# A change to a kernel

A Trainium2 kernel in Tile for eight cores. Each change is traced through the code before it is run; then its result is given, and at the end why.

## The inputs

From the reference program:

~~~python
D_MODEL = 1024
BATCH = 1
SEQ = 1024
DEPTH = 2
HEAD_DIM = 64
N_A_LAYERS = DEPTH // 2
N_B_LAYERS = DEPTH - N_A_LAYERS
MEM_LEN = 256
MEM_HEADS = 4
MEM_W = MEM_HEADS * HEAD_DIM
CONV_W = D_MODEL - MEM_W
CONV_K = 31
NSA_HEADS = (D_MODEL - MEM_W) // HEAD_DIM
NSA_W = NSA_HEADS * HEAD_DIM
NSA_KV_GROUPS = 2
HEADS_PER_GROUP = NSA_HEADS // NSA_KV_GROUPS
CMP_L = 32
CMP_STRIDE = 16
CMP_HID = 256
SEL_L = 64
N_SEL = 16
WIN = 512
Q_BLOCK = 128
D_FF = 4 * D_MODEL
KV_W = 6 * NSA_KV_GROUPS * HEAD_DIM
A_IN_W = 2 * CONV_W + MEM_W
B_IN_W = NSA_W + MEM_W + 3 * NSA_HEADS
kernel_name = 'yoco_conformer_nsa_hybrid'
~~~

The reference program's inputs, by name, type and shape, before any split over the cores:

~~~text
x: bfloat16 [1, 1024, 1024]
mem: bfloat16 [1, 256, 1024]
norm_mix_g: bfloat16 [2, 1024]
norm_mlp_g: bfloat16 [2, 1024]
mem_norm_g: bfloat16 [1024]
w_mem_kv: bfloat16 [2, 1024, 512]
mem_q_norm_g: bfloat16 [2, 64]
mem_k_norm_g: bfloat16 [2, 64]
w_out: bfloat16 [2, 1024, 1024]
w_mlp_in: bfloat16 [2, 1024, 4096]
w_mlp_out: bfloat16 [2, 4096, 1024]
a_w_in: bfloat16 [1, 1024, 1792]
a_b_glu: bfloat16 [1, 1536]
a_dw: bfloat16 [1, 31, 768]
a_dw_b: bfloat16 [1, 768]
a_ln_g: bfloat16 [1, 768]
a_ln_b: bfloat16 [1, 768]
b_w_in: bfloat16 [1, 1024, 1060]
b_gate_b: bfloat16 [1, 36]
b_q_norm_g: bfloat16 [1, 64]
kv_norm_g: bfloat16 [1024]
w_kv: bfloat16 [1024, 768]
k_norm_g: bfloat16 [3, 64]
cmp_pe_k: bfloat16 [32, 64]
cmp_pe_v: bfloat16 [32, 64]
cmp_w1_k: bfloat16 [2048, 256]
cmp_w2_k: bfloat16 [256, 64]
cmp_w1_v: bfloat16 [2048, 256]
cmp_w2_v: bfloat16 [256, 64]
~~~

## The kernel

This version passes the check below. Parts that the changes do not touch are left out, as marked.

~~~python
import numpy as np
import ml_dtypes
from concourse import mybir
import concourse.bass as bass
F32 = mybir.dt.float32
BF = mybir.dt.bfloat16
F16 = mybir.dt.float16
I32 = mybir.dt.int32
AF = mybir.ActivationFunctionType
ALU = mybir.AluOpType
AX = mybir.AxisListType
ALL = [list(range(8))]
NEG = -1.0e30
# ... lines 14 to 16 left out
def _tables():
# ... lines 18 to 23 left out
    cm = np.where((n[None, :] * 16 + 31 <= t[:, None]) & (n[None, :] < 63), 0.0, NEG)
    cm = cm.reshape(8, 128, 64)
    cmt = np.zeros((8, 128, 128))
    cmt[:, :64, :] = cm.transpose(0, 2, 1)
    percore = np.concatenate([cm, cmt], axis=2)
# ... lines 29 to 31 left out
    static_bf = np.concatenate(
        [np.eye(128), causal.T, far.T, causal, far, np.ones((128, 128))], axis=1
    ).astype(bf)
    static_h = np.concatenate([np.eye(128), np.ones((128, 128)), par.reshape(128, 128)], axis=1).astype(np.float16)
# ... lines 36 to 42 left out
def kernel(tc, ins, outs):
    nc = tc.nc
    V, S, G, T = nc.vector, nc.scalar, nc.gpsimd, nc.tensor
# ... lines 46 to 53 left out
    with es:
        cp = es.enter_context(tc.sbuf_pool(name="cp", bufs=1))
        wk = es.enter_context(tc.sbuf_pool(name="wk", bufs=1))
        pp = es.enter_context(tc.psum_pool(name="pp", bufs=1))
        def big(shape=(128, 2, 512), dt=F32, name="pbig"):
            return pp.tile(list(shape), dt, tag="big", bufs=2, name=name)
        def small(shape=(128, 512), dt=F32, name="psm"):
            return pp.tile(list(shape), dt, tag="sm", bufs=3, name=name)
        def outp(shape=(128, 6, 65), dt=F32, name="po"):
            return pp.tile(list(shape), dt, tag="po", bufs=1, name=name)
        def slot(shape, dt, name):
            return cp.tile(list(shape), dt, tag="r8", bufs=13, name=name)
        def ring(shape, name):
            return slot(shape, BF, name)
        pid = nc.sync.partition_id()
        E = mybir.EngineType
        es.enter_context(tc.manual_schedule(engines={E.PE, E.Activation, E.DVE, E.Pool, E.SP}))
        def drain(*gens):
            for g in gens:
                for _ in g:
                    pass
        def weave(main, side, rate):
            acc = 0.0
            for _ in main:
                acc += rate
                while acc >= 1.0:
                    acc -= 1.0
# ... lines 81 to 83 left out
        dw_rows = wk.tile([31, 768], BF, tag="q16", name="dw_rows")
# ... lines 85 to 98 left out
        gb = {}
        def load_g(name, ap):
            t = cp.tile([128, 1024], BF, tag="gb", bufs=2, name="g_" + name)
            dma(out=t[:], in_=ap.partition_broadcast(128))
            gb[name] = t
# ... lines 104 to 120 left out
        dma(out=g_rows[32:33, :], in_=ins["k_norm_g"][1:3, :].rearrange("a d -> (a d)").unsqueeze(0))
# ... lines 122 to 128 left out
        awq = cp.tile([128, 8, 256], BF, tag="r4", bufs=3, name="awq")
        dma(out=awq[:], in_=a_w[:, :, 1536:1792])
        memx = cp.tile([128, 2, 1024], BF, tag="r4", bufs=3, name="memx")
# ... lines 132 to 149 left out
        def touch(w):
            if gate[0] is not None:
                G.tensor_copy(w[0:1, 0, 0:1], gate[0])
# ... lines 153 to 181 left out
        def rsqrt(dst, src, eps):
            p, n = src.shape
            ve = wk.tile([128, 16], F32, tag="ve", bufs=2, name="ve")
            V.tensor_scalar(out=ve[0:p, 0:n], in0=src, scalar1=eps, scalar2=None, op0=ALU.add)
            G.tensor_tensor(out=dst, in0=ve[0:p, 0:n], in1=mhalf[0:p, :].to_broadcast([p, n]), op=ALU.pow)
        def sumsq(src, dst):
            p, n = src.shape
            jk = wk.tile([128, 1024], BF, tag="junk", bufs=2, name="jk")
            S.activation(jk[0:p, 0:n], src, AF.Square, scale=0.03125, accum_out=dst)
        def rms_of(ss):
            rs = wk.tile([128, 1], F32, tag="rs", bufs=4, name="rs")
            rsqrt(rs[0 : ss.shape[0], :], ss, 1e-6)
            return rs
        def sum_tile(n=1):
            return wk.tile([128, 4], F32, tag="ss", bufs=4, name="ss")
        def norm_split(src, rs, g, low, between=None):
            h32 = cp.tile([128, 1024], F32, tag="xres", bufs=2, name="h32")
            V.scalar_tensor_tensor(out=h32[:], in0=src, scalar=rs[:, :], in1=g[:, :], op0=ALU.mult, op1=ALU.mult)
            hi = wk.tile([128, 1024], F16, tag="h16", bufs=2, name="hi")
            S.copy(hi[:], h32[:])
            if between is not None:
# ... lines 203 to 206 left out
        def headnorm(src3, nh, gap, out3, out_lo=None, sq=None, split=False):
            fold = len(src3.shape) == 4
            view = (lambda t: t.rearrange("p (a b) d -> p a b d", a=src3.shape[1])) if fold else (lambda t: t)
            if sq is None:
                sq = wk.tile([128, 4, 64], F32, tag="hsq", bufs=2, name="hsq")
            S.activation(view(sq[:, 0:nh, :]), src3, AF.Square, scale=0.125)
            ss = wk.tile([128, 16], F32, tag="hss", bufs=2, name="hss")
            V.tensor_reduce(out=ss[:, 0:nh], in_=sq[:, 0:nh, :], axis=AX.X, op=ALU.add)
            rs = wk.tile([128, 16], F32, tag="hrs", bufs=3, name="hrs")
            if split:
                yield
            rsqrt(rs[:, 0:nh], ss[:, 0:nh], 1e-6)
            yield
            rb = rs[:, 0:nh].unsqueeze(2).to_broadcast([128, nh, 64])
            if gap is None and out_lo is None:
                V.tensor_tensor(out=(out3 if len(out3.shape) == len(src3.shape) else view(out3)), in0=src3, in1=view(rb), op=ALU.mult)
                yield
                return
            tmp = wk.tile([128, 4, 64], F32, tag="htmp", bufs=2, name="htmp")
            V.tensor_tensor(out=tmp[:, 0:nh, :], in0=src3, in1=rb, op=ALU.mult)
            if gap is not None:
                gbc = gap.unsqueeze(1).to_broadcast([128, nh, 64])
                dst = out3 if out_lo is None else tmp[:, 0:nh, :]
                V.tensor_tensor(out=dst, in0=tmp[:, 0:nh, :], in1=gbc, op=ALU.mult)
            if out_lo is not None:
                V.tensor_copy(out3, tmp[:, 0:nh, :])
                V.tensor_tensor(out=out_lo, in0=tmp[:, 0:nh, :], in1=out3, op=ALU.subtract)
            yield
        def normed(xin, rs):
            xn = wk.tile([128, 1024], F16, tag="h16", bufs=2, name="xn")
            V.tensor_scalar(out=xn[:, 0:512], in0=xin[:, 0:512], scalar1=rs[:], scalar2=None, op0=ALU.mult)
            S.activation(xn[:, 512:1024], xin[:, 512:1024], AF.Copy, scale=rs[:])
            pts = []
            for b in range(2):
                pt = small([128, 4, 128], F16, "ptn")
# ... lines 242 to 245 left out
        def with_gain(pts, dst, gc):
            V.tensor_tensor(out=dst[:, 0:4, :], in0=pts[0][:], in1=gc[:, 0:4].unsqueeze(2).to_broadcast([128, 4, 128]), op=ALU.mult)
            for k in range(4):
                S.activation(dst[:, 4 + k, :], pts[1][:, k, :], AF.Copy, scale=gc[:, 4 + k : 5 + k])
        def transpose8(h, p):
            pt = small([128, 8, 128], F16, "ptr")
# ... lines 252 to 262 left out
        G.memset(qth[64:128, :, :], 0.0)
        G.memset(km0[64:128, :, :], 0.0)
        G.memset(km0[64:65, :, :], 1.0)
        G.memset(vm0[:, :, :, 64:65], 1.0)
        dwt = small([128, 6, 32], BF, "dwt")
# ... lines 268 to 270 left out
        V.tensor_scalar(out=dwT[:], in0=dwt[:, :, 0:31], scalar1=0.5, scalar2=None, op0=ALU.mult)
        def build(j, eng, n):
            dg = dgs[j]
            for k0 in range(0, 31, n):
                m = min(n, 31 - k0)
                if eng is S:
                    for k in range(k0, k0 + m):
                        S.activation(dg[:, k, :], idb, AF.Copy, scale=dwT[:, j, k : k + 1])
                else:
                    eng.tensor_tensor(
                        out=dg[:, k0 : k0 + m, :],
                        in0=idb.unsqueeze(1).to_broadcast([128, m, 128]),
                        in1=dwT[:, j, k0 : k0 + m].unsqueeze(2).to_broadcast([128, m, 128]),
                        op=ALU.mult,
                    )
                yield
        bd = [build(0, V, 8), build(1, V, 8), build(2, S, 4), build(3, G, 8), build(4, G, 8), build(5, V, 8)]
# ... lines 288 to 296 left out
        h_m, h_ml = norm_split(xm[:], rs_m, gb["mix0"], G)
        h_h = wk.tile([128, 1024], F16, tag="h16", bufs=2, name="h_h")
        V.scalar_tensor_tensor(out=h_h[0:32, :], in0=xh[:], scalar=rs_h[0:32, :], in1=gb["mix0"][0:32, :], op0=ALU.mult, op1=ALU.mult)
        hT = cp.tile([128, 8, 160], F16, tag="hTt", bufs=2, name="hT")
        hTl = cp.tile([128, 8, 128], F16, tag="hTt", bufs=2, name="hTl")
        pt = transpose8(h_m, 128)
        V.tensor_copy(hT[:, 0:4, 32:160], pt[:, 0:4, :])
        S.copy(hT[:, 4:8, 32:160], pt[:, 4:8, :])
# ... lines 305 to 308 left out
        drain(bd[0])
        next(bd[3])
        next(bd[3])
        pvt = small([128, 256], BF, "pvt")
# ... lines 313 to 322 left out
        V.tensor_scalar(out=gk[:, 0:1], in0=gk[:, 0:1], scalar1=gk[:, 1:2], scalar2=0.125, op0=ALU.mult, op1=ALU.mult)
        for i in (2, 4):
            V.tensor_scalar(out=gk[0:64, i : i + 1], in0=gk[0:64, i : i + 1], scalar1=gk[0:64, i + 1 : i + 2], scalar2=0.125, op0=ALU.mult, op1=ALU.mult)
        bgh = cp.tile([128, 6], F32, name="bgh")
        V.tensor_scalar(out=bgh[:], in0=pv[:, 6:12], scalar1=0.5, scalar2=None, op0=ALU.mult)
        lnp = cp.tile([128, 12], F32, name="lnp")
        V.tensor_scalar(out=lnp[:], in0=pv[:, 18:30], scalar1=0.5, scalar2=None, op0=ALU.mult)
        mixT = cp.tile([128, 8, 128], F16, tag="mixT", name="mixT0")
        gm = cp.tile([128, 1, 64], F32, name="gm")
        V.tensor_tensor(out=gm[:], in0=gh[:, 0:1, :], in1=gh[:, 1:2, :], op=ALU.mult)
        V.tensor_scalar(out=gm[:], in0=gm[:], scalar1=0.125, scalar2=None, op0=ALU.mult)
# ... lines 334 to 337 left out
        def proj(j):
            ub = small([128, 2, 160], F32, "ub")
# ... lines 340 to 345 left out
            S.activation(th[:], ub[:, 1, :], AF.Tanh, bias=bgh[:, j : j + 1], scale=0.5)
            V.scalar_tensor_tensor(out=vT[:, j, :], in0=th[:], scalar=1.0, in1=ua[:], op0=ALU.add, op1=ALU.mult)
            V.tensor_scalar(out=vT[:, j, 0:32], in0=vT[:, j, 0:32], scalar1=fl[:, 0:1], scalar2=None, op0=ALU.mult)
# ... lines 349 to 354 left out
        def mem_query():
# ... lines 356 to 359 left out
            drain(hn)
            yield
            pqt = small([128, 4, 128], F16, "pqt0")
# ... lines 363 to 367 left out
            S.copy(qth[0:64, :, :], pqt[0:64, :, :])
            yield
        memT = cp.tile([128, 8, 256], F16, tag="r4", bufs=3, name="memT")
        memTl = cp.tile([128, 8, 256], F16, tag="r4", bufs=3, name="memTl")
# ... lines 372 to 379 left out
        S.copy(hTl[:], pt[:])
        pair = [norm_split(memx[:, a, :], rs_a[a], gb["mem"], V if a else G, bd[1] if a else None) for a in range(2)]
        warm(4)
        pq = outp([128, 256], F32, "pq")
# ... lines 384 to 388 left out
        for i, dst in enumerate((memT, memTl)):
            for a in range(2):
                pt = transpose8(pair[a][i], 128)
                V.tensor_copy(dst[:, 0:4, a * 128 : (a + 1) * 128], pt[:, 0:4, :])
                S.copy(dst[:, 4:8, a * 128 : (a + 1) * 128], pt[:, 4:8, :])
# ... lines 394 to 399 left out
        wkvB = cp.tile([128, 8, 256], BF, tag="r4", bufs=3, name="wkvB")
# ... lines 401 to 424 left out
        def mem_kv0():
            knd = {}
            def first(a):
                pm = small([128, 512], F32, "pm")
# ... lines 429 to 436 left out
                S.copy(vm0[:, a, :, 0:64], pm[:, 256:512].rearrange("p (h d) -> p h d", h=4))
                knd[a] = (kn, hn)
            def second(a):
                kn, hn = knd[a]
                drain(hn)
                V.tensor_copy(kn[:, :, 1, :], kn[:, :, 0, :])
            def third(a):
                kn = knd[a][0]
                asl = slice(a * 128, (a + 1) * 128)
                pk = small([128, 2, 4, 128], F16, "pk")
# ... lines 447 to 450 left out
                S.copy(km0[0:64, :, asl], pk[0:64, 1, :, :])
            for f, a in ((first, 0), (second, 0), (first, 1), (third, 0), (second, 1), (third, 1)):
# ... lines 453 to 456 left out
        def mem_kv1(km, vm):
# ... lines 458 to 465 left out
            sq = cp.tile([128, 8, 64], F32, tag="r4", bufs=3, name="hsqm")
# ... lines 467 to 469 left out
            S.copy(vm[:, :, :, 0:64], pm[:, :, 256:512].rearrange("p a (h d) -> p a h d", h=4))
            yield
            drain(hn)
            yield
            for a in range(2):
                pk = small([128, 4, 128], F16, "pk")
                for h in range(4):
                    T.transpose(pk[0:64, h, :], kn[:, 4 * a + h, :], id16)
                S.activation(km[0:64, :, a * 128 : (a + 1) * 128], pk[0:64, :, :], AF.Copy, scale=gk[0:64, 4:5])
                yield
        def query_copy(qt, h0, nh):
            qa = wk.tile([128, 6, 128], F16, tag="qa", bufs=2, name="qa")
            G.tensor_copy(qa[:, 0:nh, :], qt[:, h0 : h0 + nh, :])
            return qa
        def with_max(qa, nh, m):
            nm = wk.tile([128, 6], F16, tag="nm", bufs=3, name="nm")
            V.tensor_scalar(out=nm[:, 0:nh], in0=m[:, 0:nh], scalar1=PAD, scalar2=-1.0, op0=ALU.max, op1=ALU.mult)
            per = (nh + 1) // 2
            for b in range(2):
                pr = small([128, 512], F32, "pr")
                for i in range(per):
                    T.matmul(pr[64:65, i * 128 : (i + 1) * 128], nm[:, b * per + i : b * per + i + 1], id16, start=True, stop=True)
                S.copy(qa[64:65, b * per : (b + 1) * per, :].rearrange("p h q -> p (h q)"), pr[64:65, 0 : per * 128])
            return per
        def weighted(nh, qa, per, tiles, k_of, v_of, mask_of, np_, done, out=outp):
            po = out()
            pts = []
            def scores(kt):
                st = big((128, 2, 512), F32, "st")
                mk = mask_of(kt)
                for b in range(2):
                    o = st[0:np_, b, 0 : per * 128]
                    k_of(kt, b, o, qa, mk is None)
                    if mk is not None:
                        T.matmul(o, idb[0:np_, 0:np_], mk.unsqueeze(1).to_broadcast([np_, per, 128]), start=False, stop=True)
                pt = wk.tile([128, 2, 384], F16, tag="pt", bufs=3, name="pt")
                S.activation(pt[0:np_, :, 0 : per * 128], st[0:np_, :, 0 : per * 128], AF.Exp)
                pts.append(pt)
            def values(kt):
                for h in range(nh):
                    T.matmul(
                        po[:, h, :],
                        pts[kt][0:np_, h // per, (h % per) * 128 : (h % per + 1) * 128],
                        v_of(kt, h),
                        start=(kt == 0 and h == 0),
                        stop=(kt == tiles - 1),
# ... lines 516 to 519 left out
            for kt in range(1, tiles):
                scores(kt)
                yield
                values(kt - 1)
                yield
            values(tiles - 1)
            done(po)
            yield
        def recip_sum(po, nh):
            rc = wk.tile([128, 6], F32, tag="rc", bufs=3, name="rc")
            V.tensor_scalar(out=rc[:, 0:nh], in0=po[:, 0:nh, 64], scalar1=1e-30, scalar2=None, op0=ALU.max)
            V.reciprocal(out=rc[:, 0:nh], in_=rc[:, 0:nh])
            return rc
        def mem_attention(l, qts, out3):
            pairs = list(zip(Kmem[l], qts))
            last = len(pairs) - 1
            m = wk.tile([128, 6], F32, tag="m6", bufs=3, name="m6")
            for b in range(2):
                pm = small([128, 2, 256], F32, "pms")
                for h in range(2):
                    for i, (kt_, q) in enumerate(pairs):
                        T.matmul(pm[:, h, :], q[:, 2 * b + h, :], kt_[:, 2 * b + h, :], start=(i == 0), stop=(i == last))
                V.tensor_reduce(out=m[:, 2 * b : 2 * b + 2], in_=pm[:], axis=AX.X, op=ALU.max)
# ... lines 543 to 547 left out
            def k_of(kt, b, o, qa, stop):
                for h in range(2):
                    for i, (kt_, q) in enumerate(pairs):
                        T.matmul(o[:, h * 128 : (h + 1) * 128], kt_[:, 2 * b + h, kt * 128 : (kt + 1) * 128], q[:, 2 * b + h, :], start=(i == 0), stop=(i == last))
            def done(po):
                rc = recip_sum(po, 4)
                V.tensor_tensor(out=out3, in0=po[:, 0:4, 0:64], in1=rc[:, 0:4].unsqueeze(2).to_broadcast([128, 4, 64]), op=ALU.mult)
            yield from weighted(4, qa, per, 2, k_of, lambda kt, h: Vmem[l][:, kt, h, :], lambda kt: None, 128, done)
        def mem_branch0():
# ... lines 557 to 559 left out
            ptm = small([128, 2, 128], F16, "ptm")
# ... lines 561 to 591 left out
        drain(bd[2])
# ... lines 593 to 607 left out
        V.bn_aggr(out=mv_[:], in_=bst[:].rearrange("p a b -> p (a b)"))
        rl = wk.tile([128, 1], F32, tag="rl", name="rl")
        rsqrt(rl[:], mv_[:, 1:2], 1e-5)
        drain(mb)
        yn = wk.tile([128, 768], F16, tag="h16", bufs=2, name="yn")
        V.tensor_scalar(out=yn[:], in0=pcf[:, 0:768], scalar1=mv_[:, 0:1], scalar2=rl[:], op0=ALU.subtract, op1=ALU.mult)
        yy = wk.tile([128, 6, 128], F16, tag="yy", bufs=1, name="yy")
        ty = wk.tile([128, 6, 128], F16, tag="ty", bufs=1, name="ty")
        pyt = [small([128, 3, 128], F16, f"pyt{i}") for i in range(2)]
# ... lines 617 to 620 left out
        for j in range(3):
            V.tensor_scalar(out=yy[:, j, :], in0=pyt[0][:, j, :], scalar1=lnp[:, j : j + 1], scalar2=lnp[:, 6 + j : 7 + j], op0=ALU.mult, op1=ALU.add)
        for j in range(3, 6):
            S.activation(yy[:, j, :], pyt[1][:, j - 3, :], AF.Identity, bias=lnp[:, 6 + j : 7 + j], scale=lnp[:, j : j + 1])
        for i in range(2):
            sl = slice(3 * i, 3 * i + 3)
            S.activation(ty[:, sl, :], yy[:, sl, :], AF.Tanh)
            V.scalar_tensor_tensor(out=mixT[:, sl, :], in0=ty[:, sl, :], scalar=1.0, in1=yy[:, sl, :], op0=ALU.add, op1=ALU.mult)
        def out_proj(wo, xin, xo, early, late):
            ss = sum_tile()
            px = big((128, 2, 512), F32, "px")
            def mm(b, k, first, last):
                mT, kk_ = k
                T.matmul(px[:, b, :], mT, wo[kk_ // 4][:, kk_ % 4, b * 512 : (b + 1) * 512], start=first, stop=last)
            for n, k in enumerate(early):
# ... lines 636 to 638 left out
            for b in range(2):
# ... lines 640 to 642 left out
                V.tensor_tensor(out=xo[:, cs], in0=px[:, b, :], in1=xin[:, cs], op=ALU.add)
                sumsq(xo[:, cs], ss[:, b : b + 1])
            V.tensor_tensor(out=ss[:, 0:1], in0=ss[:, 0:1], in1=ss[:, 1:2], op=ALU.add)
            yield rms_of(ss[:, 0:1])
# ... lines 647 to 651 left out
        def mlp(l, xin, rs, g, wi, wo, finish, between, chunks):
            hm = cp.tile([128, 8, 128], F16, tag="hTt", bufs=2, name="hm")
            warm(8)
            with_gain(normed(xin, rs), hm, g)
            hid = cp.tile([128, 32, 128], F16, tag="hk", name=f"hid{l}")
            for u in range(8):
                ph = small([128, 4, 128], F32, "ph")
                for f in range(4):
                    for k in range(8):
                        T.matmul(ph[:, f, :], wi[u][:, k, f * 128 : (f + 1) * 128], hm[:, k, :], start=(k == 0), stop=(k == 7))
                r_ = wk.tile([128, 4, 128], F16, tag="relu", bufs=2, name="relu")
                S.activation(r_[:], ph[:], AF.Relu)
                V.tensor_tensor(out=hid[:, 4 * u : 4 * u + 4, :], in0=r_[:], in1=r_[:], op=ALU.mult)
            between()
            for c, (c0, c1) in enumerate(chunks):
                px = small([128, 256], F32, "pmo")
# ... lines 668 to 673 left out
        def fin0(c, cs, px):
            V.tensor_tensor(out=x2[:, cs], in0=px, in1=x1[:, cs], op=ALU.add)
# ... lines 676 to 686 left out
        def fills():
            G.memset(km1[64:128, :, :], 0.0)
            G.memset(km1[64:65, :, :], 1.0)
            G.memset(vm1[:, :, :, 64:65], 1.0)
            for t in (qtm1, qt1):
                G.memset(t[64:128, :, :], 0.0)
                G.memset(t[64:66, :, :], 1.0)
                G.memset(t[64:65, :, :], 0.0)
            G.memset(Vs[:, :, :, 64:65], 1.0)
            G.memset(Vw[:, :, :, 64:65], 1.0)
            G.memset(Vc[:, :, 64:65], 1.0)
            G.memset(Kc[64:128, :, :], 0.0)
            G.memset(Kc[64:65, :, :], 1.0)
        def between0():
            fills()
            for t in (Kg, Vg):
                G.memset(t[:, 0:7, :], 0.0)
        mlp(0, x1[:], rs_1, gT[:, 0, :], mlp0[0], mlp0[1], fin0, between0, [(256 * c, 256 * c + 256) for c in range(4)])
        mk1 = mem_kv1(km1, vm1)
        next(mk1)
# ... lines 707 to 712 stand in the diff
        hkT = cp.tile([128, 8, 128], F16, tag="hTt", bufs=2, name="hkT")
        hqT = cp.tile([128, 8, 128], F16, tag="hTt", bufs=2, name="hqT")
        pts = normed(x2[:], rs_x)
        next(mk1)
        with_gain(pts, hkT, gT[:, 2, :])
        with_gain(pts, hqT, gT[:, 3, :])
        next(mk1)
        Cg = cp.tile([128, 8, 256], F16, tag="r4", bufs=3, name="Cg")
        with tc.collective(replica_groups=ALL, shared_outs=[Kg[:, 7:15, :], Cg[:], Vg[:, 7:15, :]], sems=3) as cc:
            pkv = small([128, 512], F32, "pkv")
            for k in range(8):
                T.matmul(pkv[:], hkT[:, k, :], wkvA[:, k, :], start=(k == 0), stop=(k == 7))
            kk = wk.tile([128, 2, 2, 64], F16, tag="kk", name="kk")
# ... lines 726 to 728 left out
            S.copy(vsend[:].rearrange("p (a d) -> p a d", a=2), pkv[:].rearrange("p (a b d) -> p a b d", a=2, b=2)[:, :, 1, :])
            pu = [outp([128, 512], F32, "pu0")]
            for k in range(8):
                T.matmul(pu[0][:], hqT[:, k, :], wbs[0][:, k, :], start=(k == 0), stop=(k == 7))
            pkc_ = small([128, 256], F32, "pkc_")
            for k in range(8):
                T.matmul(pkc_[:], hkT[:, k, :], wkvB[:, k, :], start=(k == 0), stop=(k == 7))
            drain(hn)
            def q_norm(b, c0, n):
                return headnorm(pu[b][:, c0 : c0 + n * 64].rearrange("p (h d) -> p h d", d=64), n, None, q16[:, 8 * b + c0 // 64 : 8 * b + c0 // 64 + n, :], None, hsq[:, b, :, :], split=True)
            q16 = wk.tile([128, 16, 64], F16, tag="q16", name="q16")
            hsq = cp.tile([128, 2, 8, 64], F32, tag="r4", bufs=3, name="hsq8")
            q0 = q_norm(0, 0, 6)
            next(q0)
            next(mk1)
            csend0 = wk.tile([128, 256], F16, tag="vsend", bufs=3, name="csend0")
            S.copy(csend0[:], pkc_[:])
            pk = small([128, 2, 128], F16, "pk1")
            for g in range(2):
                T.transpose(pk[:, g, :], kk[:, g, :, :].rearrange("p a d -> p (a d)"), id16)
            ksend = wk.tile([128, 2, 128], F16, tag="ksend", name="ksend")
            V.tensor_scalar(out=ksend[:], in0=pk[:], scalar1=gk[:, 0:1], scalar2=None, op0=ALU.mult)
            pcs = small([128, 4, 64], F32, "pcs")
            for i in range(4):
                for p in range(2):
                    T.matmul(pcs[64 * p : 64 * p + 64, i, :], csend0[:, i * 64 : (i + 1) * 64], par16[:, p * 64 : (p + 1) * 64], start=True, stop=True)
            csend = wk.tile([128, 4, 64], F16, tag="vsend", bufs=3, name="csend")
            V.tensor_copy(csend[:], pcs[:])
            for (dst, src), r in zip(
                ((Kg[:, 7:15, :], ksend[:].rearrange("p i t -> p (i t)")), (Cg[:], csend[:].rearrange("p i t -> p (i t)")), (Vg[:, 7:15, :], vsend[:])),
                cc.sems,
            ):
# ... lines 761 to 771 stand in the diff
            n = 4 if c0 == 12 else 6
            pt = small([128, 8, 128], F16, "pqt")
            for h in range(n):
                T.transpose(pt[0:64, h, :], q16[:, c0 + h, :], id16)
            if c0 == 12:
                S.copy(qtm1[0:64, :, :], pt[0:64, 0:4, :])
            elif c0 == 0:
# ... lines 779 to 787 stand in the diff
        for i in range(2):
            T.transpose(ppe[:, i, :], pe_rows[:, i, :], idb[0:16, 0:16])
        peT = cp.tile([128, 2, 16], BF, name="peT")
        S.copy(peT[:], ppe[:])
        hb_c = cp.tile([128, 4], F32, name="hb_c")
        warm(6)
        gates = cp.tile([128, 12, 3], F32, name="gates")
        def other_queries():
            pg = small([128, 36], F32, "pg")
            for k in range(8):
                T.matmul(pg[:], hqT[:, k, :], wbg[:, k, :], start=(k == 0), stop=(k == 7))
            gf = gates[:].rearrange("p h b -> p (h b)")
            V.tensor_tensor(out=gf, in0=pg[:], in1=gateb[:], op=ALU.add)
            yield
            q_t(6)
            yield
            q_t(12)
            S.activation(gf, gf, AF.Tanh, scale=0.5)
# ... lines 806 to 812 stand in the diff
        def value_window(dst, c0, off, n):
            for g in range(2):
                G.tensor_copy(dst[:, :, g, 0:64], Vg[:, bass.ds(dg_ + off, n), c0 + g * 64 : c0 + (g + 1) * 64])
        acc = cp.tile([128, 12, 64], F32, tag="c3", name="acc")
        def gated_sums(src, n, g, br):
            rc = recip_sum(src, n)
# ... lines 819 to 827 stand in the diff
            if br is not None:
                G.tensor_tensor(out=rc[:, 0:n], in0=rc[:, 0:n], in1=gates[:, g * 6 : g * 6 + 6, br], op=ALU.mult)
            bc = rc[:, 0:n].unsqueeze(2).to_broadcast([128, n, 64])
            dst = acc[:, g * 6 : g * 6 + 6, :] if out is None else out
            if first or out is not None:
                G.tensor_tensor(out=dst, in0=ps[:, 0:n, 0:64], in1=bc, op=ALU.mult)
# ... lines 834 to 840 stand in the diff
            V.tensor_tensor(out=tmp[:], in0=po[:, :, 0:64], in1=bc, op=ALU.mult)
            V.tensor_tensor(out=mix1[:, g * 384 : g * 384 + 384].rearrange("p (h d) -> p h d", d=64), in0=acc[:, g * 6 : g * 6 + 6, :], in1=tmp[:], op=ALU.add)
        class Stage:
            ready = False
            def prepare(self):
                if self.qa_tag == "qa":
                    self.qa = wk.tile([128, 6, 128], F16, tag="qa", bufs=2, name="qa")
                else:
                    self.qa = cp.tile([128, 6, 128], F16, tag=self.qa_tag, bufs=2, name="qa")
                G.tensor_copy(self.qa[:, 0 : self.nh, :], self.qt[:, self.h0 : self.h0 + self.nh, :])
            def shift(self):
                nh, per = self.nh, self.nh // 2
                if self.m2 is not None:
                    self.m = wk.tile([128, 6], F32, tag="m6", bufs=3, name="m6")
                    V.tensor_reduce(out=self.m[:], in_=self.m2[:], axis=AX.X, op=ALU.max)
                nm = wk.tile([128, 6], F16, tag="nm", bufs=3, name="nm")
                V.tensor_scalar(out=nm[:, 0:nh], in0=self.m[:, 0:nh], scalar1=PAD, scalar2=-1.0, op0=ALU.max, op1=ALU.mult)
                yield
                for b in range(2):
                    pr = small([128, 512], F32, "pr")
                    for i in range(per):
                        T.matmul(pr[64:65, i * 128 : (i + 1) * 128], nm[:, b * per + i : b * per + i + 1], id16, start=True, stop=True)
                    (V.tensor_copy if b == 1 and self is slc0 else S.copy)(self.qa[64:65, b * per : (b + 1) * per, :].rearrange("p h q -> p (h q)"), pr[64:65, 0 : per * 128])
                self.ready = True
                yield
            def scores(self, kt):
                per, np_ = self.nh // 2, self.np_
                st = big((128, 2, 512), F32, "st")
                mk = self.mask_of(kt)
                for b in range(2):
                    o = st[0:np_, b, 0 : per * 128]
                    self.keys(kt, b, o, mk is None)
                    if mk is not None:
                        T.matmul(o, idb[0:np_, 0:np_], mk.unsqueeze(1).to_broadcast([np_, per, 128]), start=False, stop=True)
                self.pt = pt = wk.tile([128, 2, 384], F16, tag="pt", bufs=3, name="pt")
                S.activation(pt[0:np_, :, 0 : per * 128], st[0:np_, :, 0 : per * 128], AF.Exp)
                return pt
            def values(self, kt, pt):
                per = self.nh // 2
                if kt == 0:
                    self.po = outp()
                for h in range(self.nh):
                    T.matmul(
                        self.po[:, h, :],
                        pt[0 : self.np_, h // per, (h % per) * 128 : (h % per + 1) * 128],
                        self.v_of(kt, h),
                        start=(kt == 0 and h == 0),
                        stop=(kt == self.tiles - 1),
                        skip_group_check=True,
                    )
                if kt == self.tiles - 1:
                    self.finish(self.po)
        class Branch(Stage):
            nh, np_, qt = 6, 128, qt1
            def __init__(self, g, nk, koff, kidx, mask, v_of, mask_of, finish, qa_tag):
                self.__dict__.update(locals())
                self.h0, self.tiles = g * 6, nk // 128
                self.m2 = wk.tile([128, 6, 2], F32, tag="m12", bufs=3, name="m2")
            def maxima(self):
                half = self.nk // 2
                for h in range(6):
                    for i in range(2):
                        o = i * half
                        pf = small([128, 512], F32, "ps1")
                        ms_ = [(c - o, mk) for c, mk in self.mask if o <= c < o + half]
                        T.matmul(pf[:, 0:half], qt1[:, self.h0 + h, :], Ka[:, self.kidx, self.koff + o : self.koff + o + half], start=True, stop=not ms_, skip_group_check=True)
                        for i_, (c, mk) in enumerate(ms_):
                            T.matmul(pf[:, c : c + 128], idb, mk, start=False, stop=(i_ + 1 == len(ms_)), skip_group_check=True)
                        V.tensor_reduce(out=self.m2[:, h, i : i + 1], in_=pf[:, 0:half], axis=AX.X, op=ALU.max)
                        yield
            def keys(self, kt, b, o, stop):
                T.matmul(o, Ka[:, self.kidx, self.koff + kt * 128 : self.koff + (kt + 1) * 128], self.qa[:, b * 3 : b * 3 + 3, :], start=True, stop=stop)
        class Compressed(Stage):
            nh, np_, tiles, qt, m2 = 6, 64, 1, qt1, None
            def __init__(self, g, finish, qa_tag):
                self.__dict__.update(locals())
                self.h0 = g * 6
            def maxima(self):
                self.m = wk.tile([128, 6], F32, tag="m6", bufs=3, name="m6")
                ps = small([128, 6, 64], F32, "psc")
                T.matmul(ps[:], idb, pc_t[:, 0:64].unsqueeze(1).to_broadcast([128, 6, 64]), start=True, stop=False, skip_group_check=True)
                for h in range(6):
                    T.matmul(ps[:, h, :], qt1[:, self.h0 + h, :], Kc[:, self.g, :], start=False, stop=(h == 5), skip_group_check=True)
                V.tensor_reduce(out=self.m[:], in_=ps[:], axis=AX.X, op=ALU.max)
                yield
            def mask_of(self, kt):
                return pc_t[0:64, 64:192]
            def v_of(self, kt, h):
                return Vc[:, self.g, :]
            def keys(self, kt, b, o, stop):
                T.matmul(o, Kc[:, self.g, :], self.qa[:, b * 3 : b * 3 + 3, :], start=True, stop=stop)
        class Memory(Stage):
            nh, np_, tiles, qt, h0, m2 = 4, 128, 2, qtm1, 0, None
            def __init__(self, finish, qa_tag):
                self.__dict__.update(locals())
            def maxima(self):
                self.m = wk.tile([128, 6], F32, tag="m6", bufs=3, name="m6")
                for b in range(2):
                    pm = small([128, 2, 256], F32, "pms")
                    for h in range(2):
                        T.matmul(pm[:, h, :], qtm1[:, 2 * b + h, :], km1[:, 2 * b + h, :], start=True, stop=True)
                    V.tensor_reduce(out=self.m[:, 2 * b : 2 * b + 2], in_=pm[:], axis=AX.X, op=ALU.max)
                    yield
            def mask_of(self, kt):
                return None
            def v_of(self, kt, h):
                return vm1[:, kt, h, :]
# ... lines 948 to 955 stand in the diff
            return Branch(g, 640, 384, 2 + g, ((0, far), (512, caus)), lambda kt, h: Vw[:, kt, g, :], lambda kt: {0: farT, 4: causT}.get(kt), finish, tag)
# ... lines 957 to 969 stand in the diff
            pkc = [None]
# ... lines 971 to 977 stand in the diff
                        T.matmul(ph[:, 128:129], w, peT[:, i, lp : lp + 1], start=False, stop=(lp == 15), skip_group_check=True)
                        if lp % 4 == 3:
                            yield
                    S.copy(hb_c[:, it : it + 1], ph[:, 128:129])
                    S.activation(uu[:, it, :], ph[:, 0:128], AF.Identity, bias=hb_c[:, it : it + 1])
                    S.activation(u2[:, it, :], uu[:, it, :], AF.Square)
            def gelu(i):
                sl = slice(2 * i, 2 * i + 2)
                V.scalar_tensor_tensor(out=u2[:, sl, :], in0=u2[:, sl, :], scalar=1.0 / 0.044715, in1=uu[:, sl, :], op0=ALU.add, op1=ALU.mult)
                yield
                S.activation(u2[:, sl, :], u2[:, sl, :], AF.Tanh, scale=0.7978845608028654 * 0.044715)
                yield
                V.scalar_tensor_tensor(out=ge[:, sl, :], in0=u2[:, sl, :], scalar=1.0, in1=uu[:, sl, :], op0=ALU.add, op1=ALU.mult)
                for _ in range(3):
                    yield
            def keys_end():
                yield from gelu(0)
                pkc = small([128, 64], F32, "pkc")
# ... lines 996 to 998 left out
                V.tensor_scalar(out=kc_raw[:, 0, :], in0=pkc[:], scalar1=0.5, scalar2=None, op0=ALU.mult)
# ... lines 1000 to 1004 left out
                drain(hn)
                for _ in range(3):
                    yield
                pkt = small([128, 128], F16, "pkt")
                T.transpose(pkt[0:64, :], kc16[:, 0, :], id16)
                V.tensor_scalar(out=Kc[0:64, :, :], in0=pkt[0:64, :].rearrange("p (g n) -> p g n", g=2), scalar1=gk[0:64, 2:3], scalar2=None, op0=ALU.mult)
                yield
            def values_end():
                yield from gelu(1)
                pvc = small([64, 2, 64], F32, "pvc")
# ... lines 1015 to 1017 left out
                S.activation(Vc[:, :, 0:64], pvc[:], AF.Copy, scale=0.5)
# ... lines 1019 to 1022 left out
                next(ke, None)
                yield
            ve_ = values_end()
            for _ in ke:
                next(ve_, None)
                yield
            yield from ve_
        def mixed(a, b, n=1):
            for _ in a:
                for _ in range(n):
                    next(b, None)
                yield
        def chain(*gens):
            for g in gens:
# ... lines 1037 to 1044 stand in the diff
        wo1 = load_wout(1)
        mlp1 = load_mlp(1)
        def take(g, n):
            for _ in range(n):
                next(g, None)
                yield
# ... lines 1051 to 1057 stand in the diff
        value_window(Vw, 128, 3, 5)
        key_window(3)
# ... lines 1060 to 1068 stand in the diff
            yield
            yield from between
            for st in sts:
# ... lines 1072 to 1080 stand in the diff
            call(cmp1.prepare),
            shifted((cmp0, cmp1), take(slc1_max, 4)),
            call(slc1.prepare),
            slc1_max,
            call(win1.prepare),
            shifted((slc1,), take(win1_max, 4)),
# ... lines 1087 to 1094 stand in the diff
                next(side)
            pts.append(st.scores(kt))
            owed += rates[n]
            while owed >= 1.0:
                owed -= 1.0
                next(side, None)
            if n >= 2:
                seq[n - 2][0].values(seq[n - 2][1], pts[n - 2])
        drain(side)
        mixT1 = cp.tile([128, 8, 128], F16, tag="mixT", name="mixT1")
        x3 = cp.tile([128, 1024], F32, tag="xres", bufs=2, name="x3")
        def transposed(ks):
            pt = small([128, 8, 128], F16, "ptr")
# ... lines 1108 to 1114 stand in the diff
        op1 = out_proj(wo1, x2[:], x3, [(mixT1[:, k, :], k) for k in (0, 1, 2, 6, 7)], [(mixT1[:, k, :], k) for k in (3, 4, 5)])
        for n in range(len(seq) - 2, len(seq)):
            seq[n][0].values(seq[n][1], pts[n])
        next(op1)
        pt = transposed((3, 4, 5))
        V.tensor_copy(mixT1[:, 3:6, :], pt[:, 0:3, :])
        rs_3 = next(op1)
        out_v = outs[0][0, :, :].rearrange("(r t) d -> t r d", r=8)
        chunks = [(0, 256), (256, 512), (512, 768), (768, 896), (896, 1024)]
        fins, cc1 = [], []
        def between1():
            for i in range(2):
                fins.append(slot([128, 2, 8, 256], BF, f"fin{i}"))
            views = []
# ... lines 1129 to 1133 left out
        def fin1(c, cs, px):
# ... lines 1135 to 1137 left out
            V.tensor_tensor(out=ob, in0=px, in1=x3[:, cs], op=ALU.add)
# ... lines 1139 to 1142 left out
~~~

## The check

Each version is built for the chip and then run in the instruction-level simulator with its race detector on. The run must end, and the outputs must be finite and agree with the reference within bounds. A version can fail by a data race, a semaphore race, a deadlock, NaN or inf, wrong values, a read of memory that it has not written, or a refusal by the build. The simulator fills memory that was never written with NaN and refuses most reads of bytes that still belong to an earlier tile. Tile gives a tile its slot at its first write; tiles of one tag take their slots in the order in which the code first writes them, while other ready work may be reordered; a deadlock over slots is found when the kernel is built.

## Change 1, to the kernel above

~~~diff
--- before.py
+++ after.py
@@ -707,6 +707,7 @@
         Ka = cp.tile([128, 4, 1024], F16, tag="hk", name="Ka")
         for i in range(4):
             dma(out=Ka[64:128, i, :], in_=d_kr[bass.ds(pid, 1), :, :].rearrange("o p f -> (o p) f"))
+        dv, dg_ = V.partition_id(), G.partition_id()
         s2s = sum_tile()
         V.tensor_reduce(out=s2s[:, 0:1], in_=s2_[:], axis=AX.X, op=ALU.add)
         rs_x = rms_of(s2s[:, 0:1])
@@ -761,11 +762,15 @@
                 inc = cc.remote_dma_broadcast_einops(dst, src, remote_sem=r, repeat="R p f -> S p R f")
                 cc.wait_inc(r, inc, acquire=[dst])
         gate[0] = Vg[0:1, 7, 0:1]
+        C2 = cp.tile([128, 4, 520], F16, tag="r4", bufs=3, name="C2")
+        G.memset(C2[:, :, 512:520], 0.0)
         next(q0)
         next(mk1)
         pu.append(big((128, 2, 512), F32, "pu1")[:, 0, :])
         for k in range(8):
             T.matmul(pu[1][:], hqT[:, k, :], wbs[1][:, k, :], start=(k == 0), stop=(k == 7))
+            if k == 4:
+                drain(mk1)
         gate[0] = Cg[0:1, 0, 0:1]
         drain(q0)
         def q_t(c0):
@@ -779,9 +784,21 @@
                 V.tensor_copy(qt1[0:64, 0:6, :], pt[0:64, 0:6, :])
             else:
                 S.copy(qt1[0:64, 6:12, :], pt[0:64, 0:6, :])
-        q1 = [q_norm(1, 0, 8), q_norm(0, 384, 2)]
-        for g in q1:
-            next(g)
+        def late_queries():
+            S.activation(hsq[:, 1, :, :], pu[1].rearrange("p (h d) -> p h d", d=64), AF.Square, scale=0.125)
+            p0 = pu[0][:, 384:512].rearrange("p (h d) -> p h d", d=64)
+            S.activation(hsq[:, 0, 6:8, :], p0, AF.Square, scale=0.125)
+            ss = wk.tile([128, 16], F32, tag="hss", bufs=2, name="hss")
+            V.tensor_reduce(out=ss[:, 0:10], in_=hsq[:].rearrange("p a h d -> p (a h) d")[:, 6:16, :], axis=AX.X, op=ALU.add)
+            rs = wk.tile([128, 16], F32, tag="hrs", bufs=3, name="hrs")
+            yield
+            rsqrt(rs[:, 0:10], ss[:, 0:10], 1e-6)
+            yield
+            V.tensor_tensor(out=q16[:, 6:8, :], in0=p0, in1=rs[:, 0:2].unsqueeze(2).to_broadcast([128, 2, 64]), op=ALU.mult)
+            V.tensor_tensor(out=q16[:, 8:16, :], in0=pu[1].rearrange("p (h d) -> p h d", d=64), in1=rs[:, 2:10].unsqueeze(2).to_broadcast([128, 8, 64]), op=ALU.mult)
+            yield
+        q1 = late_queries()
+        next(q1)
         warm(3)
         q_t(0)
         ppe = small([128, 2, 16], BF, "ppe")
@@ -806,7 +823,6 @@
             V.tensor_scalar(out=gf, in0=gf, scalar1=1.0, scalar2=0.5, op0=ALU.add, op1=ALU.mult)
             yield
         mix1 = cp.tile([128, 1024], F16, tag="xm", name="mix1")
-        dv, dg_ = V.partition_id(), G.partition_id()
         def key_window(i, eng=G, d=dg_):
             a, g = divmod(i, 2)
             eng.tensor_copy(Ka[0:64, i, :].rearrange("p (r t) -> p r t", t=128), Kg[64 * a : 64 * a + 64, bass.ds(d, 8), g * 128 : (g + 1) * 128])
@@ -819,9 +835,9 @@
             if br is not None:
                 V.tensor_tensor(out=rc[:, 0:n], in0=rc[:, 0:n], in1=gates[:, g * 6 : g * 6 + 6, br], op=ALU.mult)
             return rc[:, 0:n].unsqueeze(2).to_broadcast([128, n, 64])
-        def combine(po, n, g, br, first, out=None):
+        def combine(po, n, g, br, first, out=None, last=None):
             ps = cp.tile([128, 6, 65], F32, tag="r4", bufs=3, name="posb")
-            S.copy(ps[:, 0:n, :], po[:, 0:n, :])
+            (V.tensor_copy if g and not first else S.copy)(ps[:, 0:n, :], po[:, 0:n, :])
             rc = wk.tile([128, 6], F32, tag="rcp", bufs=2, name="rcp")
             G.tensor_scalar(out=rc[:, 0:n], in0=ps[:, 0:n, 64], scalar1=1e-30, scalar2=None, op0=ALU.max)
             G.tensor_tensor(out=rc[:, 0:n], in0=rc[:, 0:n], in1=minus1[:, 0:1].to_broadcast([128, n]), op=ALU.pow)
@@ -834,7 +850,8 @@
             else:
                 tmp = wk.tile([128, 6, 64], F32, tag="ctmp", bufs=1, name="ctmp")
                 G.tensor_tensor(out=tmp[:], in0=ps[:, 0:n, 0:64], in1=bc, op=ALU.mult)
-                G.tensor_tensor(out=dst, in0=dst, in1=tmp[:], op=ALU.add)
+                fin = dst if last is None else last
+                G.tensor_tensor(out=fin, in0=dst, in1=tmp[:], op=ALU.add)
         def combine_last(po, g, br):
             bc = gated_sums(po, 6, g, br)
             tmp = wk.tile([128, 6, 64], F32, tag="ctmp", bufs=1, name="ctmp")
@@ -948,8 +965,8 @@
             def keys(self, kt, b, o, stop):
                 for h in range(2):
                     T.matmul(o[:, h * 128 : (h + 1) * 128], km1[:, 2 * b + h, kt * 128 : (kt + 1) * 128], self.qa[:, 2 * b + h, :], start=True, stop=True)
-        def branch_end(n, g, br, first, out=None):
-            return lambda po: combine(po, n, g, br, first, out)
+        def branch_end(n, g, br, first, out=None, last=None):
+            return lambda po: combine(po, n, g, br, first, out, last)
         def slc_stage(g, tag):
             return Branch(g, 1024, 0, g, ((896, caus),), lambda kt, h: Vs[:, kt, g, :], lambda kt: causT if kt == 7 else None, branch_end(6, g, 1, g == 0), tag)
         def win_stage(g, finish, tag):
@@ -957,13 +974,11 @@
         slc0, slc1 = slc_stage(0, "qa"), slc_stage(1, "hTt")
         win0, win1 = win_stage(0, branch_end(6, 0, 2, False), "gb"), win_stage(1, lambda po: combine_last(po, 1, 2), "qa")
         mem1 = Memory(branch_end(4, 0, None, True, mix1[:, 768:1024].rearrange("p (h d) -> p h d", h=4)), "qa")
-        cmp0, cmp1 = Compressed(0, branch_end(6, 0, 0, False), "gb"), Compressed(1, branch_end(6, 1, 0, True), "hTt")
+        cmp0, cmp1 = Compressed(0, branch_end(6, 0, 0, False, None, mix1[:, 0:384].rearrange("p (h d) -> p h d", d=64)), "gb"), Compressed(1, branch_end(6, 1, 0, True), "hTt")
         def compress():
-            C2 = cp.tile([128, 4, 520], F16, tag="r4", bufs=3, name="C2")
-            G.memset(C2[:, :, 512:520], 0.0)
-            yield
             for i in range(4):
                 (V.tensor_copy if i < 2 else S.copy)(C2[:, i, 0:512].rearrange("p (r t) -> p r t", t=64), Cg[:, :, i * 64 : (i + 1) * 64])
+            yield
             uu2 = cp.tile([128, 2, 4, 128], F32, tag="r4", bufs=3, name="uu2")
             uu, u2 = uu2[:, 0, :, :], uu2[:, 1, :, :]
             ge = wk.tile([128, 4, 128], F16, tag="relu", bufs=2, name="ge")
@@ -971,7 +986,7 @@
             def hidden(i):
                 for t in range(2):
                     it = i * 2 + t
-                    ph = (small if t else outp)([128, 129], F32, "phid")
+                    ph = (outp if t else small)([128, 129], F32, "phid")
                     for lp in range(16):
                         w = w1[i][:, lp, t * 128 : (t + 1) * 128]
                         T.matmul(ph[:, 0:128], w, C2[:, 2 * i : 2 * i + 2, lp : lp + 505 : 8], start=(lp == 0), stop=(lp == 15), skip_group_check=True)
@@ -1037,8 +1052,7 @@
                 yield from g
         cm = compress()
         oq = other_queries()
-        for g in q1:
-            next(g)
+        next(q1)
         next(cm)
         key_window(0, V, dv)
         slc0.prepare()
@@ -1051,7 +1065,9 @@
         def call(f, *a):
             f(*a)
             yield
-        pre = chain(iter((None,)), call(drain, q1[1]), take(cm, 3), call(drain, q1[0]), cm, oq, mk1)
+        early = chain(call(mem1.prepare), mem1.maxima(), mem1.shift())
+        others = chain(oq, iter((None,)), early)
+        pre = chain(iter((None,)), take(cm, 4), call(drain, q1), take(cm, 2), mixed(take(others, 12), cm), cm, others)
         key_window(2)
         value_window(Vs, 0, 0, 8)
         key_window(1)
@@ -1060,9 +1076,8 @@
         drain(mixed(slc0.maxima(), pre, 2))
         drain(slc0.shift())
         win0.prepare()
-        early = chain(pre, call(mem1.prepare), mem1.maxima())
         slc1_max, win1_max = slc1.maxima(), win1.maxima()
-        shifts = {st: st.shift() for st in (mem1, win0, cmp0, cmp1, slc1, win1)}
+        shifts = {st: st.shift() for st in (win0, cmp0, cmp1, slc1, win1)}
         def shifted(sts, between):
             for st in sts:
                 next(shifts[st])
@@ -1072,9 +1087,9 @@
                 drain(shifts[st])
                 yield
         side = chain(
-            mixed(win0.maxima(), early),
-            early,
-            shifted((mem1, win0), take(slc1_max, 4)),
+            mixed(win0.maxima(), pre),
+            pre,
+            shifted((win0,), take(slc1_max, 4)),
             call(cmp0.prepare),
             cmp0.maxima(),
             cmp1.maxima(),
@@ -1087,8 +1102,8 @@
             win1_max,
             shifted((win1,), ()),
         )
-        seq = [(st, kt) for st in (slc0, mem1, win0, cmp0, cmp1, slc1, win1) for kt in range(st.tiles)]
-        rates = [3.0] * 10 + [2.2] * 15 + [0] * 5
+        seq = [(st, kt) for st in (mem1, slc0, win0, cmp0, cmp1, slc1, win1) for kt in range(st.tiles)]
+        rates = [0] * 2 + [2.5] * 8 + [2.2] * 15 + [0] * 5
         pts, owed = [], 0.0
         for n, (st, kt) in enumerate(seq):
             while not st.ready:
@@ -1108,7 +1123,6 @@
             for i, k in enumerate(ks):
                 T.transpose(pt[:, i, :], mix1[:, k * 128 : (k + 1) * 128], id16)
             return pt
-        S.copy(mix1[:, 0:384], acc[:, 0:6, :].rearrange("p h d -> p (h d)"))
         pt = transposed((0, 1, 2, 6, 7))
         S.copy(mixT1[:, 0:3, :], pt[:, 0:3, :])
         S.copy(mixT1[:, 6:8, :], pt[:, 3:5, :])
~~~

### Trace

1. The diff in order.
- `dv, dg_` move up to just after the `Ka` DMAs (registers on V and G).
- `C2` (tag `r4`, bufs 3) and its memset move from `compress` to after the collective.
- `drain(mk1)` enters the `pu[1]` loop at `k == 4` (tag `sm`, `km1`).
- `q1` becomes one generator, `late_queries` (`hsq`, `hss`, `hrs`, `q16`, `pu`).
- `combine` gains `last` and a V copy for `g and not first`; `cmp0` writes `mix1[:, 0:384]` and the final S copy goes.
- `compress` makes its copies on its first step; `phid` swaps tags: `sm` for t=0, `po` for t=1.
- `pre`, `early`, `others`, `side`, `shifts`, `seq` and `rates` are reordered; mem1 comes first.

2. Registers. `key_window(i, eng=G, d=dg_)` is defined after the new assignment, and `key_window(0, V, dv)` and `value_window` come later still. Every use follows its definition.

3. `r4` slots. Is a third slot free when `G.memset(C2[:, :, 512:520], 0.0)` is issued? The tiles near it are `wkvB`, `hsqm`, `Cg`, `hsq8`, `C2`.
- `wkvB` ends at the `pkc_` matmuls, which are written earlier.
- `hsqm` is the square buffer of mk1's `headnorm`; the `tensor_reduce` that reads it precedes that generator's first yield, unless the hidden lines 467 to 469 hold back its start. The printed `drain(hn)` sits two yields before the transposes.
- The live tiles are then `Cg`, `hsq8`, `C2`: three.

`uu2` is first written after t=0 of `hidden(0)`, when the C2 copies have read `Cg` and the reduce in `late_queries` has read `hsq8`. The `posb` tiles come later. No wait points at an instruction written after it.

4. C2 bytes. The copies fill columns 0:512 of all four rows and the memset fills 512:520. The matmul reads `lp : lp + 505 : 8`, whose largest index is 15 + 504 = 519. Everything read has been written. V and S wait for `Cg` at these copies, but this core's three broadcasts are already written inside the collective block, so no peer's `Cg` depends on what follows them.

5. `drain(mk1)` mid-accumulation. Does a transpose break the group in `pu[1]`? `pu[1]` is half of a `big` tile; `pk` is a `small` tile, hence another bank. The Trainium skill's PSUM page limits a first matmul's clearing to the bank it writes, and a transpose overwrites. The accumulated bits of `pu[1]` survive. `km1` rows 0:64 are written here, ahead of mem1's reads. Removing `mk1` from `pre` loses nothing, since it is exhausted.

6. `late_queries`. The first step squares `pu[1]` into `hsq[:, 1]` and heads 6 and 7 into `hsq[:, 0, 6:8]`. The flattened view `[:, 6:16, :]` has 10 heads, and `ss[:, 0:10]` matches. Then `rs[:, 0:2]` scales heads 6:8 and `rs[:, 2:10]` scales heads 8:16. `pu[1]` is already an access pattern, and its rearrange to 8 by 64 covers 512 columns. Each V instruction has one PSUM tensor input plus an SBUF one. Step two is the rsqrt at `next(q1)`, step three comes at `call(drain, q1)`. `q_t(0)` meanwhile reads only heads 0:6, finished by `drain(q0)`.

7. The single `po` slot. `pu[0]` holds it until `drain(q1)`. Can `phid` ask for it too early? `cm` step 1 is the copies. In `pre`, `take(cm, 4)` runs steps 2 to 5, the four yields of t=0, now in `sm`. Then q1 drains, which issues the last read of `pu[0]`. `take(cm, 2)` runs steps 6 and 7: the S reads of t=0, then t=1 opens `po`. The reader of `pu[0]` is therefore written before the next owner. The old order would have blocked there; the tag swap is what suits the new one.

8. Does mem1 ask for `po` while a `phid` is open? `others` has 3 steps of `oq`, 1 empty, 1 prepare, 2 maxima, 2 shift: 9, all inside `take(others, 12)`. `pre` up to the end of that mix is 1 + 4 + 1 + 2 + 12 = 20 steps. `drain(mixed(slc0.maxima(), pre, 2))` gives 12 × 2 = 24. `hidden(0)` takes `cm` steps 2 to 9; if the unprinted driver runs `hidden(1)` next, as the printed `next(ke, None)` and `yield` suggest, it takes 10 to 17 and its last reads are at step 18. The mix ends at step 19. So mem1 is ready and `po` free of `phid` before the `seq` loop; `values` of mem1 comes at n = 2.

9. t=0 of `phid` stays open over four yields while `pf` and `pms` come and go. Each of those is read before its generator's next yield, so one slot stays occupied and two circulate. No second `small` in the printed code is held over a yield together with it.

10. mem1's inputs. `q_t(12)` is in step 3 of `oq`, before prepare; it reads `q16` heads 12:16, drained at `pre` step 6. `m` is written by maxima, then shift writes row 64 of `qa` and sets `ready`. Tag `qa` holds slc0 and mem1; win1's copy comes in `side` after slc1's maxima. Reaching win0 at n = 10 needs its shift, which is earlier in `side`; n = 2 to 9 pay only 20 side steps, and `mixed(win0.maxima(), pre)` alone takes 12, so slc0's reads are written before win1 prepares.

11. `seq` arithmetic. 2 + 8 + 5 + 1 + 1 + 8 + 5 = 30; rates 2 + 8 + 15 + 5 = 30. `pt` number n takes the slot of n-3, whose values were issued at n-1. Kc and Vc: all of `pre` precedes `cmp0.maxima` in `side`.

12. Combining group 0. slc0 has `first` true and writes `acc`; win0 adds; cmp0 takes the else branch with `last` set, so `mix1[:, 0:384]` gets acc + tmp in fp16. cmp0 is group 0's last in `seq`, so the removed S copy has a full substitute. The transposes of blocks 0, 1, 2 read those columns afterwards. G touches only SBUF; the PSUM read `ps` from `po` is by V or S, which the skill's PSUM page allows. slc1, with `g` 1 and `first` false, takes the V copy.

13. Weighing. The riskiest new access is `phid` at t=1 claiming the one `po` slot that `pu[0]` held; `call(drain, q1)`, placed after `take(cm, 4)`, closes it. Next is mem1's `po`, closed by the 24 steps of `pre`. Unprinted parts of `mem_kv1` and `compress` leave some doubt. The forecast is that the version passes.

Verdict before the run: it passes the check (chance of passing: 84 in 100).

### Result

The version passed the check.

## Why change 1 passed

A near version deadlocked:

~~~text
concourse.bass_interp.DeadlockException: Deadlock detected!
Tile phid_1815 (needed by I-1816, InstMatmult from kernel.py::992) is waiting for a slot of tag 'po' of pool 'pp' (bufs=1); all of that tag's slots are held by pu0_1641.
Tile wp1_1_1789 (needed by I-1790, InstDMACopy from kernel.py::173) is waiting for a slot of tag 'r8' of pool 'cp' (bufs=13); all of that tag's slots are held by w1k_456, w1v_460, wi1_0_1771, wi1_1_1773, wi1_2_1775, wi1_3_1777, wi1_4_1779, wi1_5_1781, wi1_6_1783, wi1_7_1785, wo1_0_1766, wo1_1_1769, wp1_0_1787.
If the tiles on a line above must be live at the same time, raise bufs= for their tag or give some of them another tag.
[cut]
~~~

From that version to this one:

~~~diff
--- before.py
+++ after.py
@@ -987,5 +987,5 @@
                 for t in range(2):
                     it = i * 2 + t
-                    ph = (small if t else outp)([128, 129], F32, "phid")
+                    ph = (outp if t else small)([128, 129], F32, "phid")
                     for lp in range(16):
                         w = w1[i][:, lp, t * 128 : (t + 1) * 128]
~~~

The tightest place is the single `po` slot. `pu[0]` holds it until the third step of `late_queries` reads `p0`, and `pre` issues that step in `call(drain, q1)`, after `take(cm, 4)`. Those four `cm` steps issue the t=0 `phid` matmuls. `(outp if t else small)` gives that tile tag `sm`; only t=1, opened by `take(cm, 2)` after the drain, asks for `po`.

The near version had `(small if t else outp)`, so t=0 asked for `po` before the last read of `pu[0]` had been issued. Its message names that wait: `phid_1815` waits for tag `po`, held by `pu0_1641`.

The cycle is likely this one. The matmul blocks `T`. The reduces of `slc0.maxima()`, interleaved by `mixed(..., pre, 2)`, need later `T` matmuls and stand on `V` ahead of the `q16[:, 6:8, :]` read that would free `pu[0]`. The `r8` line looks like a consequence, since `w1k` and `w1v` stay held for `hidden`.

The deciding rule, from the code and the message: with bufs=1, the last reader of the old tile must not stand behind the new tile's first write. The kernel before the change could use `outp` for t=0 because `call(drain, q1[1])` preceded `take(cm, 3)`.

On a chip. No chip run of this version is shown, and a pass in the simulator leaves that open.

The trace in hindsight. The forecast was right. Step 7 decided it, placing `call(drain, q1)` between the t=0 and t=1 tiles. One sentence there is false: "The old order would have blocked there". The earlier `pre` ran `call(drain, q1[1])`, the `pu[0]` part, before `take(cm, 3)`, so its t=0 in `po` did not block. What blocks is the old tag choice under the new `pre`. Two smaller slips change nothing in the verdict. Step 3 puts `drain(hn)` two yields before the transposes, but the printed `mem_kv1` has one yield between it and the first of them. Step 6 gives each V instruction a PSUM input, which holds only for the two multiplies into `q16`; the `tensor_reduce` and the add in `rsqrt` read SBUF alone. The other counts hold on recount: 9 steps of `others`, 20 of `pre` against 24, 10 heads, index 519, 30 entries of `seq`. Steps 3 and 8 leaned on left-out lines of `mem_kv1` and of the `compress` driver. The pass settles that the `r4` and `po` slots suffice in this build.

To carry over. When a change delays the last read of a tile in a one-slot tag, run the interleaved generators step by step and check that the tag's next tile is first written only after that read has been issued.
